# A change to a kernel

A Trainium2 kernel in raw Bass. Each change is traced through the code before it is run; then its result is given, and at the end why.

## The inputs

From the reference program:

~~~python
D_MODEL = 1024
BATCH = 1
SEQ = 512
DEPTH = 1
NSA_HEADS = 8
NSA_KV_GROUPS = 2
NSA_HEAD_DIM = 64
CMP_LEN = 32
CMP_STRIDE = 16
CMP_HIDDEN = 128
SLC_LEN = 64
N_SELECT = 16
WINDOW = 512
Q_BLOCK = 128
FORCE_SCORE = 1e4
HGRN_HEADS = 4
HGRN_KEY_DIM = 128
HGRN_VAL_DIM = 128
HGRN_CHUNK = 64
D_FF = -(-8 * D_MODEL // (3 * 256)) * 256
RMS_EPS = 1e-6
NSA_WIDTH = NSA_HEADS * NSA_HEAD_DIM
NSA_KV_WIDTH = NSA_KV_GROUPS * NSA_HEAD_DIM
HGRN_KEY_WIDTH = HGRN_HEADS * HGRN_KEY_DIM
HGRN_VAL_WIDTH = HGRN_HEADS * HGRN_VAL_DIM
MIX_WIDTH = NSA_WIDTH + HGRN_VAL_WIDTH
IN_SIZES = (NSA_WIDTH,) + (NSA_KV_WIDTH,) * 6 + (3 * NSA_HEADS, HGRN_KEY_WIDTH, HGRN_KEY_WIDTH, HGRN_VAL_WIDTH, HGRN_VAL_WIDTH)
IN_WIDTH = sum(IN_SIZES)
DEPTH_2 = 2
CHUNK = 64
EPS = 1e-6
ROPE_THETA = 10000.0
SB_HEAD_DIM = 64
SB_WIDTH = D_MODEL // 2
SB_HEADS = SB_WIDTH // SB_HEAD_DIM
DF_HEAD_DIM = 64
DF_WIDTH = D_MODEL - SB_WIDTH
DF_HEADS = DF_WIDTH // (2 * DF_HEAD_DIM)
D_FF_2 = 4 * D_MODEL
def setup_inputs(seed=0):
    out = dict(first_inputs(seed))
    for name, value in second_inputs(seed + 1).items():
        if name != "x":
            out[name + "_2"] = value
    return out
def setup_inputs(seed=0):
    import zlib
    import numpy as np
    out = dict(_drawn_inputs(seed))
    spreads = {}
    factors = {'norm_mix': 3.627,
     'q_norm': 8.0,
     'k_norm': 8.0,
     'hgrn_o_norm': 6.555,
     'norm_ffn': 3.841,
     'attn_norm_2': 5.419,
     'subln_norm_2': 64.0,
     'lam_q2_2': 29.674,
     'mlp_norm_2': 11.608,
     'final_norm_2': 8.019,
     'lam_q1_2': 4.921,
     'lam_k1_2': 5.487}
    for name, (base, spread) in spreads.items():
        noise = np.random.default_rng([zlib.crc32(name.encode()), seed]).standard_normal(out[name].shape)
        drawn = base * np.exp(spread * noise) if base else spread * noise
        out[name] = jnp.asarray(drawn.astype(out[name].dtype))
    for name, factor in factors.items():
        out[name] = (out[name] * factor).astype(out[name].dtype)
    return out
~~~

## The kernel

This version passes the check below. Parts that the changes do not touch are left out, as marked.

~~~python
import math
from contextlib import ExitStack
import numpy as np
import concourse.bass as bass
from concourse import mybir
F32 = mybir.dt.float32
F32R = mybir.dt.float32r
BF16 = mybir.dt.bfloat16
I32 = mybir.dt.int32
ALU = mybir.AluOpType
ACT = mybir.ActivationFunctionType
AX = mybir.AxisListType
# ... lines 13 to 15 left out
P3 = ((0, 0), (0, 1), (1, 0))
class Idle:
    def then_inc(self, sem, by):
        return self
# ... lines 20 to 28 left out
    def wait_ge(self, sem, v):
        if v > self.past.get(str(sem), 0):
            self.past[str(sem)] = v
            self.eng.wait_ge(sem, v)
# ... lines 33 to 45 left out
    def copyA(self, out, in_):
        return self.eng.activation(out, in_, ACT.Copy)
    def copyV(self, out, in_):
        return self.eng.tensor_copy(out, in_)
    def tt(self, out, a, b, op):
        return self.eng.tensor_tensor(out, a, b, op)
# ... lines 52 to 58 left out
        return self.eng.tensor_reduce(out, a, AX.X, op, negate=negate)
# ... lines 60 to 72 left out
LATENCY = {"PE": 0.2, "ACT": 0.14, "DVE": 0.12, "POOL": 0.1, "SP": 4.0, "FREE": 0.0}
class Plan:
    def __init__(self, T):
        self.T, self.steps, self.rings, self.last = T, {}, {}, {}
    def ring(self, name, n, *first):
        self.rings[name] = (n, [first] * n)
    def add(self, key, eng, dur, *after, seq=None, pri=5, take=(), lat=None):
        if seq is not None:
            after = after + ((self.last[seq],) if seq in self.last else ())
            self.last[seq] = key
        assert key not in self.steps, key
        self.steps[key] = (eng, dur, tuple(a for a in after if a is not None), pri, take, LATENCY[eng] if lat is None else lat)
    def run(self, start):
        T, end = self.T, {}
        free = {e: start for e in LATENCY}
# ... lines 88 to 91 left out
        for n, (key, (eng, dur, after, pri, take, lat)) in enumerate(self.steps.items()):
# ... lines 93 to 98 left out
        while True:
# ... lines 100 to 113 left out
            t, _, _, key, eng = best
            _, dur, _, _, take, lat = self.steps[key]
# ... lines 116 to 118 left out
            for name, until in take:
                n, slots = self.rings[name]
# ... lines 121 to 133 left out
        self.items = items
# ... lines 135 to 141 left out
        before, self.out[i] = self.out[i], release
# ... lines 143 to 153 left out
def decoder_program(nc, x_d, norm_mix, w_in, q_norm, k_norm, cmp_pos_k, cmp_pos_v, cmp_k_w1, cmp_k_w2,
# ... lines 155 to 170 left out
    NR, NS = 4, 4
# ... lines 172 to 191 left out
    hT = (r.t("hTh", [128, 8, 512], F32R), r.t("hTl", [128, 8, 512], F32R))
    r = Region(RAW0, SP0)
    raw = [r.t("raw%d" % i, [128, 1024]) for i in range(NR)]
    r = Region(SP0, TMP0)
    whi = [r.t("whi%d" % i, [128, 1024], F32R) for i in range(NS)]
    wlo = [r.t("wlo%d" % i, [128, 1024], F32R) for i in range(NS)]
    r = Region(TMP0, X0)
    quad = r.t("htmp", [128, 4, 512])
# ... lines 200 to 203 left out
    us = [(r.t("uh%d" % i, [128, 512], F32R), r.t("ul%d" % i, [128, 512], F32R)) for i in range(4)]
    gtmp = [r.t("gtmp%d" % i, [128, 512]) for i in range(3)]
# ... lines 206 to 282 left out
    ps = [es.enter_context(nc.psum_tensor("ps%d" % i, [128, 512], F32)) for i in range(8)]
    def f32(ap):
        return ap.bitcast(F32)
# ... lines 286 to 288 left out
    def cols(w, segs, order=range(4)):
# ... lines 290 to 320 left out
    def doubles(nk):
        odd = nk // 2 % 2
        return [(0, 1)] * odd + [(p, 2) for p in range(odd, nk // 2, 2)]
# ... lines 324 to 333 left out
    U = {}
    w_ins, w_outs = (w_in[0], w_in_2[0], w_in_2[1]), (w_out[0], w_o_2[0], w_o_2[1])
    for m in range(3):
        for name, _, _, segs in (IN2 if m else IN1):
# ... lines 338 to 349 left out
    T = {}
    U_last, U_mm = {}, {}
    NG = {m: 8 if m else 11 for m in range(3)}
    NK = {m: 32 if m else 22 for m in range(3)}
    BANK = dict(P1=(4, 5), P5=(6, 7), P6=(2, 3), P7=(0, 1), P2=(4, 2), P3=(5, 3), P4=(6, 7))
    ONE, TWO = ("P7", "P1"), ("P6", "P5")
    UPB = ((2, 3, 6, 7), (0, 1, 4, 5))
    def a_order(m):
# ... lines 358 to 364 stand in the diff
        ds = doubles(NK[m])
        order = []
        for p, n in ds[:-1]:
# ... lines 368 to 374 stand in the diff
            if p <= q < p + n:
                return p, n, first
            first += n + 1
# ... lines 378 to 394 stand in the diff
    def dV(n):
        return 0.08 + 0.00104 * n
    def dG(n):
        return 0.28 + 0.0017 * n
    def nsa_items():
        items = []
        for qi in range(4):
            nh = (4, 2, 2, 2)[qi]
            for g in range(2):
                items.append(dict(kind="cmp", qi=qi, g=g, nh=4, c0=0, m=32, first=True, last=False))
# ... lines 405 to 422 left out
    def late_items():
        items = []
# ... lines 425 to 434 left out
    def stick_items():
        items = []
# ... lines 437 to 445 left out
        return sum(N for _, _, N in part) if len(part[0]) == 3 else 128 * sum(len(ts) for _, ts in part)
# ... lines 447 to 471 left out
        for name, kind, ni, segs in (IN2 if m else IN1):
# ... lines 473 to 496 left out
        for name, kind, i, n, used, j in pieces_in(m):
# ... lines 498 to 528 left out
    def units_used(m):
        used = {}
        for name, kind, ni, segs in (IN2 if m else IN1):
# ... lines 532 to 541 left out
    def plan_first():
        P = Plan(T)
# ... lines 544 to 549 left out
        used = units_used(0)
# ... lines 551 to 582 left out
        for kind in ("q", "kv"):
# ... lines 584 to 649 left out
        for it in NSA:
            i, qi, g, N, nh = it["i"], it["qi"], it["g"], it["N"], it["nh"]
            np_ = len(it["parts"])
# ... lines 653 to 689 left out
    def plan_late(m, start):
        P = Plan(T)
        for name, n in (("T", 4), ("O", 2), ("G", 2), ("p2", 4), ("t2", 2)):
            P.ring(name, n)
        used = units_used(m)
        plan_weights(P, U["in", m, "D0"], len(used), lambda i: used[i])
        key = "a%d" % m
# ... lines 697 to 746 left out
        kept = []
# ... lines 748 to 774 left out
    def ffn_times(m, t):
        def chunk(key, unit, mm=None):
# ... lines 777 to 786 left out
        for g in range(NG[m]):
# ... lines 788 to 793 left out
        for p in range(NK[m] // 2):
            T["uS", m, p] = max(T["u", m, 2 * p], T["u", m, 2 * p + 1]) + 0.1
        for i in range(U["up", m, 1], U["dn", m]):
            T["whi", i] = T["used", i - NS] - 0.1
            T["wlo", i] = T["whi", i] + 1.2
# ... lines 799 to 821 stand in the diff
            P.add(("sw", (m, p)), "DVE", 0.38 * k, ("ul", (m, "W", doubles(NK[m])[n - 2][0])) if n >= 2 else ("ul", (m, "Y", np_ - 1)), pri=3)
# ... lines 823 to 830 stand in the diff
            P.add(("xadd", ("dn", m, 2 * r, 1, "U2")), "DVE", 0.66, ("cP", ("P7", m, 1)), seq="xs", pri=6)
            P.add(("xadd", ("U3", m, r)), "DVE", 0.66, seq="xs", pri=6)
            P.add(("xadd", ("dn", m, 2 * r + 1, 1, "U3")), "DVE", 1.2, seq="xs", pri=6)
# ... lines 834 to 840 stand in the diff
        return P
    narrow = {U["dB", 0] + 1}
    for m in range(3):
        for p, M, r in a_order(m):
            U_mm[a_unit(m, p, M)] = ("dn", m, "A", p, M, r)
        for q, M, r in b_order(m):
            U_mm[b_unit(m, q, M)] = ("dn", m, "B", q, M, r)
    jobs = []
    def job_times(m):
        n = (19, 12, 12)[m]
        todo = [(f, p) for f in range(3) for p in range(NK[f] // 2)][len(jobs):len(jobs) + n]
# ... lines 852 to 861 left out
    P = plan_first()
# ... lines 863 to 867 left out
        P = plan_down(m)
# ... lines 869 to 880 left out
    def up(name, key=None, by=1):
        count[name] = count.get(name, 0) + by
        if key is not None:
            assert state["emit"] or (name, key) not in table, (name, key)
            table[name, key] = count[name]
        return sems.get(name, name), by
    def at(name, key):
        if state["emit"]:
            return sems[name], table[name, key]
        return name, 0
    def cell(m, key, n):
        if (m, key) not in cells:
# ... lines 893 to 899 left out
    def ncell(key, t, j=0):
# ... lines 901 to 918 left out
        key = (m, name, i)
# ... lines 920 to 943 left out
    STEPS = [(h, lv) for h in range(4) for lv in range(-1, 10)]
    SQ = [("hq", h) for h in range(4)] + [("q", t) for t in range(4)] + [("kv", t) for t in range(4)] + \
         [("fin", qi, g) for qi in range(4) for g in range(2)]
    def totals(h, lv):
# ... lines 948 to 953 stand in the diff
        return v.rearrange("p (r a n) -> p a r n", a=2, n=128)[:, a]
    def s_of(i, n):
        return sdif[i][:, 0:n, :, :].rearrange("p c r n -> p (c r n)")
    def sp_program(sp):
        def weights():
            for i, (nk, n, pieces) in enumerate(plan):
                yield (0.15, 0.35, 0.45, 0.65)[i] if i < NR else T["raw", i]
                if i >= NR:
                    sp.wait_ge(*at("wlo", i - NR))
                for k in needs.get(i, ()):
                    sp.wait_ge(*at("tst%d" % q_of[k], k))
                dst = raw[i % NR][:, 0:nk * n].rearrange("p (k n) -> p k n", k=nk)
                for j, (o, c, src) in enumerate(pieces):
                    sp.dma(dst[:, :, o:o + c], src).then_inc(*up("raw%d" % (i % NR), i if j == len(pieces) - 1 else None, 16))
# ... lines 968 to 1042 left out
    def pe_program(pe):
        tring, fring, oring = Ring([4, 5, 2, 3, 6]), Ring([4, 5]), Ring([7])
        def gemm_in(m):
            key = "a%d" % m if m else "n1"
            order = [(c[0], c[2]) for c in chunks(m)]
# ... lines 1048 to 1073 left out
        def gemm_out(m):
            mk = "m%d" % m
            order = [(t, half, 0) for half in range(2) for t in range(4)] + [(t, half, 1) for t in range(4) for half in range(2)]
            used = [c for c in chunks(m)]
            before = {c[4] % 2: ev(m, c[0], c[2]) for c in used[-2:]}
            for n, (t, half, part) in enumerate(order):
                b = n % 2
                bank_of["op", m, t, half, part] = b
                for ji, j in enumerate((2, 3) if part == 0 else (0, 1)):
# ... lines 1083 to 1093 left out
                    pe.wait_ge(*at("wlo", unit))
# ... lines 1095 to 1099 left out
        def gemm_up(m):
            key = "f%d" % m
            for g in range(NG[m]):
                B = UPB[g % 2]
                for part in range(2 if g == 0 else 1):
                    lo, hi = (256 * part, 256 * part + 256) if g == 0 else (0, 512)
                    for j in range(4):
                        for i in range(4):
# ... lines 1108 to 1114 left out
                            pe.wait_ge(*at("wlo", unit))
# ... lines 1116 to 1123 left out
                                    pe.wait_ge(*at("hTl", (key, 3, 1)))
                            for kk in range(2):
                                for a, c in P3:
                                    ins = pe.mm(ps[b][:, lo:hi], (whi, wlo)[a][unit % NS][:, 512 * kk + 128 * i:512 * kk + 128 * i + 128],
# ... lines 1128 to 1134 stand in the diff
                pe.wait_ge(*at("wlo", unit))
                y = M in ("P5", "P7")
                pe.wait_ge(*at("ul", (m, "Y" if y else "X", p)))
                if p == 0:
# ... lines 1139 to 1145 stand in the diff
                    ins = pe.mm(ps[b][:, :], st[a][:, c0:c0 + 128], (whi, wlo)[c][unit % NS][:, w0:w0 + 512], p == 0 and (a, c) == (0, 0), p == np_ - 1 and a == 1)
                ins.then_inc(*up("mm", ("dn", m, "A", p, M, r)))
            for q, M, r in b_order(m):
                yield T["dn", m, "B", q, M, r]
                p, n, _ = of_double(m, q)
                unit, b = b_unit(m, q, M), BANK[M][r]
                pe.wait_ge(*at("wlo", unit))
# ... lines 1153 to 1159 stand in the diff
                    ins = pe.mm(ps[b][:, :], st[a][:, c0:c0 + 128], (whi, wlo)[c][unit % NS][:, w0:w0 + 512], q == 0 and (a, c) == (0, 0), q == np_ - 1 and a == 1)
                ins.then_inc(*up("mm", ("dn", m, "B", q, M, r)))
        def norm(key):
            for t in range(4):
# ... lines 1164 to 1184 left out
        def mix_tiles(m):
# ... lines 1186 to 1572 left out
                 mix_tiles(0), gemm_out(0), norm("f0"), gemm_up(0), gemm_down(0)]
# ... lines 1574 to 1577 left out
    def act_program(act):
# ... lines 1579 to 1588 left out
        def norm(key):
            for t in range(4):
                yield T["sq", (key, t)]
                h = norm_buf(key, t)
                if t >= 2 and key != "n1":
                    act.wait_ge(*(at("out%d" % (t - 2), (t - 2, 1)) if key == "z" else at("ntr", (key, t - 2, 1))))
                for done in x_ready(key)(t):
                    act.wait_ge(*at(*done))
                act.act(h[:, :], x[:, t, :], ACT.Square, acc=ncell(key, t)).then_inc(*up("sq", (key, t)))
        def norm_hi(key):
            for t in range(4):
                for half in range(2):
                    yield T["hTh", (key, t, half)]
                    act.wait_ge(*at("ntr", (key, t, half)))
                    src = ps[bank("n", key, t, half)][:, :].rearrange("p (k n) -> p k n", k=4)
                    act.copyA(hT[0][:, 4 * half:4 * half + 4, 128 * t:128 * t + 128], src).then_inc(*up("hTh", (key, t, half)))
        def mix_tiles(m):
            mk = "m%d" % m
            for t in range(4):
                for j in (2, 3):
                    yield T["mTh", (mk, t, j)]
                    act.wait_ge(*at("mtr", (m, t, j)))
                    act.wait_ge(*at("mm", ("in",) + let_go(m, t, j)))
                    src = ps[bank("mT", m, t, j)][:, 0:256].rearrange("p (k n) -> p k n", k=2)
                    act.copyA(hT[0][:, 2 * j:2 * j + 2, 128 * t:128 * t + 128], src).then_inc(*up("mTh", (mk, t, j)))
        def mix_straight(m):
            mk = "m%d" % m
            for t, j in straight(m):
                yield T["mSh", (mk, t, j)]
                act.wait_ge(*(at("fS", (m, j // 2, t, j % 2)) if m else at("fin", (t, j))))
                act.wait_ge(*at("mm", LAST_IN[m] if m else ("in",) + let_go(0, t, j)))
                if m:
                    act.copyA(hT[0][:, j, 256 * t:256 * t + 256], buf(("st", m, t, j), stS[0])[:, :]).then_inc(*up("mSh", (mk, t, j)))
                else:
                    act.copyA(hT[0][:, 2 * j:2 * j + 2, 128 * t:128 * t + 128],
                              mixLT[:, 2 * j:2 * j + 2, 128 * t:128 * t + 128]).then_inc(*up("mSh", (mk, t, j)))
# ... lines 1625 to 1765 left out
        def nsa_exp():
# ... lines 1767 to 1787 left out
        def nsa_hi():
            for it in NSA:
                for pi, (b0, b1) in enumerate(it["parts"]):
                    yield T["pth", (it["i"], pi)]
                    i, m, w = it["i"], it["m"], 128 * (b1 - b0)
                    pair, before = tring.take(("npv", (i, pi)))
                    buf_of["t1", i, pi] = pair
                    for done in before:
                        act.wait_ge(*at(*done))
                    act.wait_ge(*at("ptr", (i, pi)))
                    act.copyA(pair[0][0:m, 0:w], ps[bank("nt", i, pi)][0:m, 0:w]).then_inc(*up("pth", (i, pi)))
        def nsa_fin():
            for it in NSA:
                if it["last"]:
                    qi, g = it["qi"], it["g"]
                    yield T["fc", (qi, g)]
                    sq_free(("fin", qi, g))
                    act.wait_ge(*at("npv", (it["i"], len(it["parts"]) - 1)))
                    act.copyA(sqt[0:64, :], ps[bank("o", qi, g)][64:128, :]).then_inc(*up("fc", (qi, g)))
# ... lines 1807 to 1839 left out
        def late_exp(m):
# ... lines 1841 to 1857 left out
            order = [(lring.n + i) % 4 for i in range(4)]
# ... lines 1859 to 1876 left out
        def late_copy(m):
            for it in LATE:
                i = it["i"]
                if i % 3:
# ... lines 1881 to 1885 left out
                    act.copyA(t2[i % 2][:, 0:w], ps[bank("lt", m, i)][:, 0:w]).then_inc(*up("ltA", (m, i)))
        def stick_copy(m):
# ... lines 1888 to 1890 left out
            for it in STICK:
                for u_, part in enumerate(it["units"]):
# ... lines 1893 to 1899 left out
                    act.copyA(pair[0][:, 0:w], ps[bank("lt", k)][:, 0:w]).then_inc(*up("lth", k))
# ... lines 1901 to 1910 left out
        def stick_fin(m):
            done = ("skt", (m, 1, 3))
            for it in STICK:
                if it["last"]:
# ... lines 1915 to 1919 left out
                    act.copyA(sqS[0:64, :], ps[bank("lo", fin)][64:128, :]).then_inc(*up("fC", fin))
        def up_evac(m):
            for g in range(NG[m]):
                for i in range(2 if m == 0 else 4):
                    k = ("up", m, 0, 1, i, 3) if g == 0 else ("up", m, g, i, 3)
                    yield T[k] + CH + 0.05
                    s, before = gring.take(("ueV", (0, g, i + 2)) if m == 0 else ("uP", (m, 4 * g + i)))
                    buf_of["gt", m, g, i] = s
                    for done in before:
# ... lines 1929 to 1974 stand in the diff
            act.copyA(identR[:, :], ident[:, :]).then_inc(*up("idA", "R"))
            act.copyA(identB[:, :], ident[:, :]).then_inc(*up("idA", "B"))
            yield T["evV", (0, "hi", 1)] + 1.0
            act.wait_ge(*at("lb", 0))
            act.act(cst[:, 16:24], cst[:, 16:24], ACT.Exp).then_inc(*up("ce", 0))
            yield T["evV", (0, "hi", 1)] + 3.0
# ... lines 1981 to 1990 stand in the diff
        stage = Ring(stS)
        def weights():
            for i, (nk, n, _) in enumerate(plan):
                yield T["wlo", i]
                dve.wait_ge(*at("whi", i))
                w = nk * n
                dve.tt(wlo[i % NS][:, 0:w], raw[i % NR][:, 0:w], f32(whi[i % NS][:, 0:w]), ALU.subtract).then_inc(*up("wlo", i))
        def norm(key):
            for t in range(4):
                yield T["nrm", (key, t)]
                dve.wait_ge(*at("rs", (key, t)))
                dve.wait_ge(*at("g", key))
                for done in x_ready(key)(t):
                    dve.wait_ge(*at(*done))
                h, c = norm_buf(key, t), ncell(key, t)
                for half in range(2):
                    o = slice(512 * half, 512 * half + 512)
                    ins = dve.stt(h[:, o], x[:, t, o], c, gbc[:, o], ALU.mult, ALU.mult)
                    ins.then_inc(*(up("fin_", (t, half)) if key == "z" else up("nrm", (key, t, half))))
        def norm_lo(key):
            for t in range(4):
                for half in range(2):
# ... lines 2013 to 2016 left out
                    dve.tt(hT[1][o], src, f32(hT[0][o]), ALU.subtract).then_inc(*up("hTl", (key, t, half)))
        def mix_tiles(m):
            mk = "m%d" % m
            for t in range(4):
                for j in (2, 3):
                    yield T["mTl", (mk, t, j)]
                    dve.wait_ge(*at("mTh", (mk, t, j)))
                    src = ps[bank("mT", m, t, j)][:, 0:256].rearrange("p (k n) -> p k n", k=2)
                    o = (slice(None), slice(2 * j, 2 * j + 2), slice(128 * t, 128 * t + 128))
                    dve.tt(hT[1][o], src, f32(hT[0][o]), ALU.subtract).then_inc(*up("mTl", (mk, t, j)))
        def out_add(m):
            for t, half, part in [(t, half, 0) for half in range(2) for t in range(4)] + [(t, half, 1) for t in range(4) for half in range(2)]:
# ... lines 2029 to 2036 left out
                xs = x[:, t, 512 * half:512 * half + 512]
                dve.tt(xs, ps[bank("op", m, t, half, part)][:, :], xs, ALU.add).then_inc(*up("xadd", ("op", m, t, half, part)))
        def down_add(m):
            np_ = NK[m] // 2
            for r in range(2):
# ... lines 2042 to 2057 stand in the diff
                yield T["xadd", ("dn", m, t, 1, "U2")]
                dve.wait_ge(*at("xadd", ("op", m, t, 1, 1)))
                dve.wait_ge(*at("xadd", ("U2", m, r)))
                xs = x[:, t, 512:1024]
                dve.tt(xs, xs, quad[:, r, :], ALU.add).then_inc(*up("xadd", ("dn", m, t, 1, "U2")))
                yield T["xadd", ("U3", m, r)]
                dve.wait_ge(*at("cP", ("P7", m, r)))
                dve.wait_ge(*at("xadd", ("dn", m, t, 1, "U2")))
                dve.tt(quad[:, r, :], quad[:, r, :], gtmp[r][:, :], ALU.add).then_inc(*up("xadd", ("U3", m, r)))
# ... lines 2067 to 2069 left out
                xs = x[:, t + 1, :].rearrange("p (c n) -> p c n", c=2)
                dve.tt(xs, xs, bc(quad[:, r, :], 1, [128, 2, 512]), ALU.add).then_inc(*up("xadd", ("dn", m, t + 1, 1, "U3")))
                yield T["xadd", ("dn", m, t + 1, 1)]
                dve.wait_ge(*at("cP", ("P5", m, r)))
                dve.wait_ge(*at("xadd", ("dn", m, t + 1, 1, "U3")))
                xs = x[:, t:t + 2, 512:1024]
                dve.tt(xs, xs, bc(quad[:, 2 + r, :], 1, [128, 2, 512]), ALU.add).then_inc(*up("xadd", ("dn", m, t + 1, 1)))
            for r in range(2):
                t = 2 * r
                for M, tile, half, before in (("P2", t, 0, ("dn", m, t, 0, "P1")), ("P3", t, 1, ("dn", m, t + 1, 1)), ("P4", t + 1, 0, ("dn", m, t + 1, 1, "U3"))):
                    yield T["xadd", ("dn", m, tile, half)]
                    dve.wait_ge(*at("xadd", before))
                    dve.wait_ge(*at("mm", ("dn", m, "B", np_ - 1, M, r)))
                    xs = x[:, tile, 512 * half:512 * half + 512]
                    dve.tt(xs, xs, ps[BANK[M][r]][:, :], ALU.subtract if M == "P4" else ALU.add).then_inc(*up("xadd", ("dn", m, tile, half)))
        def weight_sums():
            for m, k, q in jobs:
# ... lines 2087 to 2089 left out
                dve.tt(v[:, 3, :], v[:, 3, :], v[:, 1, :], ALU.subtract).then_inc(*up("tsum", (k, "a")))
                yield T["ts", k] + 0.75
                dve.wait_ge(*at("tsum", (k, "a")))
                dve.tt(v[:, 1, :], v[:, 1, :], v[:, 0, :], ALU.subtract).then_inc(*up("tsum", (k, "b")))
# ... lines 2094 to 2098 left out
                dve.tt(v[:, 2, :], v[:, 0, :], v[:, 2, :], ALU.subtract).then_inc(*up("tsum", k))
        def evac1():
            for name, kind, i, n, used in chunks(0):
# ... lines 2102 to 2106 left out
                if name == "hi":
                    dve.wait_ge(*at("mm", ("in", 0, name, i, 3)))
                    dve.copyV(hv[:, i, :], ps[b][:, :]).then_inc(*up("evV", key))
# ... lines 2110 to 2363 left out
        def nsa_fin():
# ... lines 2365 to 2435 left out
        def late_weight(m):
            for it in LATE:
# ... lines 2438 to 2441 left out
                zc, c, Z = cell(m, ("zc", i), 2 * nh), cell(m, ("c", i), nh), cell(m, ("Z", half, qi), 2)
# ... lines 2443 to 2474 left out
        def stick_copy(m):
            for it in STICK:
                for u_, part in enumerate(it["units"]):
# ... lines 2478 to 2481 left out
                    dve.tt(lo[:, 0:w], ps[bank("lt", k)][:, 0:w], f32(hi[:, 0:w]), ALU.subtract).then_inc(*up("ltl", k))
        def late_fin(m):
            for it in LATE:
                if it["last"]:
                    half, qi, i = it["half"], it["qi"], it["i"]
                    yield T["fO", (m, half, qi)]
                    Z, c = cell(m, ("Z", half, qi), 2), cell(m, ("fc", half, qi), 2)
                    out = mixR2[:, qi, 256 * half:256 * half + 256].rearrange("p (h d) -> p h d", h=2)
                    dve.wait_ge(*at("lzt", (m, i)))
                    dve.recip(Z, Z).then_inc(*up("fz", (m, half, qi)))
# ... lines 2492 to 2504 left out
        def stick_fin(m):
            yield T["in", (m, "D0", 0, 0)]
            stage.reset(("fr", (m, 1, 3)))
            for it in STICK:
                if it["last"]:
                    fin, t, kt = (m,) + it["fin"], it["pair"], 2 * it["half"] + it["h"] // 2
                    yield T["fS", fin]
                    st, before = stage.take(("mSl", ("m%d" % m, t, kt)))
# ... lines 2513 to 2520 left out
        def up_evac(m):
            if m == 0:
                for g in range(NG[0]):
                    for i in range(2, 4):
                        k = ("up", 0, 0, 1, i, 3) if g == 0 else ("up", 0, g, i, 3)
                        yield T[k] + CH + 0.1
                        dve.wait_ge(*at("ueA", (0, g, i - 2)))
                        dve.wait_ge(*at("mm", k))
                        dve.tt(u[:, 2 * g + i - 2, :], ps[bank("up", 0, g, i)][:, :], buf(("gt", 0, g, i - 2), gtmp[0])[:, :],
                               ALU.mult).then_inc(*up("ueV", (0, g, i)))
        def u_basis(m):
            for p in range(NK[m] // 2):
                yield T["uS", m, p]
                for k in (2 * p, 2 * p + 1):
                    dve.wait_ge(*at(*u_ready(m, k)))
                a11, a21 = half_of(u[:, 2 * p, :], 0), half_of(u[:, 2 * p, :], 1)
                dve.tt(a21, a21, a11, ALU.subtract).then_inc(*up("uS", (m, p, "a")))
# ... lines 2538 to 2549 stand in the diff
                a11, s2 = half_of(u[:, 2 * p, :], 0), half_of(u[:, 2 * p, :], 1)
                dve.wait_ge(*at("uS", (m, p)))
                if p >= 2:
# ... lines 2553 to 2571 stand in the diff
                yield T["sw", (m, p)]
                dve.wait_ge(*(at("ul", (m, "W", ds[i - 2][0])) if i >= 2 else at("ul", (m, "Y", NK[m] // 2 - 1))))
# ... lines 2574 to 2588 stand in the diff
            dve.wait_ge(*at("c", "all"))
            dve.tt(cst[:, 24:28], l0, l1, ALU.max).then_inc(*up("lbx", 0))
            dve.wait_ge(*at("lbx", 0))
            dve.tt(l0, l0, cst[:, 24:28], ALU.subtract)
            dve.tt(l1, l1, cst[:, 24:28], ALU.subtract).then_inc(*up("lb", 0))
# ... lines 2594 to 2615 left out
            dve.tt(cst[:, 12:14], cst[:, 26:28], cst[:, 24:26], ALU.subtract).then_inc(*up("lbx", 5))
# ... lines 2617 to 2621 left out
                 compress(), hgrn(), hgrn_taken(), nsa_max(), nsa_weight(), nsa_lo(), nsa_fin(), mix_tiles(0), out_add(0), norm("f0"), norm_lo("f0"), up_evac(0),
# ... lines 2623 to 2628 left out
    def pool_program(pool):
# ... lines 2630 to 2635 left out
        def norm(key):
            for t in range(4):
                yield T["rs", (key, t)]
                pool.wait_ge(*at("sq", (key, t)))
                rsqrt(ncell(key, t), 1.0 / 1024, (key, t))
# ... lines 2641 to 2733 left out
        def mix_straight(m):
            mk = "m%d" % m
            for t, j in straight(m):
                yield T["mSl", (mk, t, j)]
                pool.wait_ge(*at("mSh", (mk, t, j)))
                if m:
                    o = (slice(None), j, slice(256 * t, 256 * t + 256))
                    pool.tt(hT[1][o], buf(("st", m, t, j), stS[0])[:, :], f32(hT[0][o]), ALU.subtract).then_inc(*up("mSl", (mk, t, j)))
                else:
                    o = (slice(None), slice(2 * j, 2 * j + 2), slice(128 * t, 128 * t + 128))
                    pool.tt(hT[1][o], mixLT[o], f32(hT[0][o]), ALU.subtract).then_inc(*up("mSl", (mk, t, j)))
# ... lines 2745 to 2767 left out
        def up_evac(m):
            for g in range(NG[m]):
                for i in range(4):
                    k = ("up", m, 0, 1, i, 3) if g == 0 else ("up", m, g, i, 3)
                    yield T[k] + CH + 0.8
                    s = buf(("gt", m, g, i), gtmp[0])
                    pool.wait_ge(*at("ueA", (m, g, i)))
                    if g == NG[m] - 1 and i == 0:
                        pool.wait_ge(*at("tst1", last_jobs(m)[1][0]))
                    pool.tt(u[:, 4 * g + i, :], s[:, :], s[:, :], ALU.mult).then_inc(*up("uP", (m, 4 * g + i)))
# ... lines 2778 to 2787 left out
    with es:
# ... lines 2789 to 2792 left out
        def _(eng):
            pe_program(Lane(eng))
        @block.scalar
        def _(eng):
            act_program(Lane(eng))
        @block.vector
        def _(eng):
            dve_program(Lane(eng))
        @block.gpsimd
        def _(eng):
            pool_program(Lane(eng))
        @block.sync
        def _(eng):
# ... lines 2806 to 2820 left out
def kernel(**inputs):
# ... lines 2822 to 2828 left out
    for name in _INS:
        a = _np.ascontiguousarray(inputs[name])
        arrays[f"in_{name}_dram"] = a
        args.append(nc.dram_tensor(f"in_{name}_dram", a.shape, _mybir.dt.from_np(a.dtype), kind="ExternalInput").ap())
    for i, (shape, dtype) in enumerate(_OUTS):
        dt = _mybir.dt.from_np(_np.dtype(dtype))
        args.append(nc.dram_tensor(f"out_{i}_dram", shape, dt, kind="ExternalOutput").ap())
# ... lines 2836 to 2839 left out
~~~

## The check

Each version is built for the chip and then run in the instruction-level simulator with its race detector on. The run must end, and the outputs must be finite and agree with the reference within bounds. A version can fail by a data race, a semaphore race, a deadlock, NaN or inf, wrong values, a read of memory that it has not written, or a refusal by the build. The simulator fills memory that was never written with NaN and refuses most reads of bytes that still belong to an earlier tile.

## Change 1, to the kernel above

~~~diff
--- before.py
+++ after.py
@@ -358,7 +358,9 @@
         np_ = NK[m] // 2
         steady = TWO + ONE if m else ONE + TWO
         order = [(p, M, r) for p in range(np_ - 2) for M in steady for r in range(2)]
-        return order + [(p, M, r) for M in ("P1", "P6", "P5", "P7") for r in range(2) for p in (np_ - 2, np_ - 1)]
+        order += [(np_ - 2, M, r) for M in ("P5", "P7") for r in range(2)]
+        order += [(p, M, r) for M in ("P1", "P6") for r in range(2) for p in (np_ - 2, np_ - 1)]
+        return order + [(np_ - 1, M, r) for M in ("P5", "P7") for r in range(2)]
     def a_unit(m, p, M):
         return U["dn", m] + 2 * p + ((M in TWO) if m == 0 else (M in ONE))
     def b_order(m):
@@ -368,7 +370,9 @@
             order += [(q, M, r) for q in range(p, p + n) for M in ("P2", "P3") for r in range(2)]
             order += [(q, "P4", r) for q in range(p, p + n) for r in range(2)]
         p, n = ds[-1]
-        return order + [(q, M, r) for r in range(2) for M in ("P2", "P3", "P4") for q in range(p, p + n)]
+        for r in range(2):
+            order += [(q, M, r) for q in range(p, p + n) for M in ("P2", "P3")] + [(q, "P4", r) for q in range(p, p + n)]
+        return order
     def of_double(m, q):
         first = U["dB", m]
         for p, n in doubles(NK[m]):
@@ -378,17 +382,20 @@
     def b_unit(m, q, M):
         p, n, first = of_double(m, q)
         return first + n if M == "P4" else first + q - p
-    def b_slots(m):
-        order, slots = [], {}
-        np_ = NK[m] // 2
-        free = [(2 * ((np_ - 2 + j) % 2) + y, ("dn", m, "A", np_ - 1, "P7" if y else "P6", 1)) for y in range(2) for j in range(2)]
-        for p, n in doubles(NK[m]):
-            order += [("Z", q) for q in range(p, p + n)] + [("W", p)]
-        uses = {}
-        for q, M, r in b_order(m):
-            uses["W" if M == "P3" else "Z", of_double(m, q)[0] if M == "P3" else q] = ("dn", m, "B", q, M, r)
-        for i, key in enumerate(order):
-            slots[key] = (free[i % 4][0], free[i][1] if i < 4 else uses[order[i - 4]])
+    def token_slots(m):
+        uses, items = {}, []
+        steps = [(("X" if M in ("P1", "P6") else "Y", p), ("dn", m, "A", p, M, r)) for p, M, r in a_order(m)]
+        steps += [(("W", of_double(m, q)[0]) if M == "P3" else ("Z", q), ("dn", m, "B", q, M, r)) for q, M, r in b_order(m)]
+        for n, (item, key) in enumerate(steps):
+            if item not in uses:
+                items.append(item)
+            uses[item] = (n, key)
+        free, slots = {i: (-1, None) for i in range(12)}, {}
+        for item in items:
+            edge = item in (("X", 0), ("Y", 0), ("X", 1), ("Y", 1)) or item[0] in "ZW" and of_double(m, item[1])[0] == doubles(NK[m])[-1][0]
+            s = min(range(4 if edge else 12), key=lambda i: (free[i][0], i))
+            slots[item] = (s, free[s][1] or (("up", m, NG[m] - 1, 3, 3) if s >= 4 else None))
+            free[s] = uses[item]
         return slots
     def dA(n):
         return 0.07 + 0.00084 * n
@@ -799,23 +806,22 @@
             T["raw", i] = T["wlo", i - NR] + 1.3
     def plan_down(m):
         P = Plan(T)
-        np_ = NK[m] // 2
+        np_, slots = NK[m] // 2, token_slots(m)
         for i in range(U["dn", m], U["end", m]):
-            P.add(("raw", i), "SP", 0.3, ("wlo", i - NR), seq="raw", lat=4.2)
-            P.add(("whi", i), "ACT", 0.7 if i in narrow else 1.02, ("raw", i), ("used", i - NS), seq="whi", pri=1)
+            P.add(("raw", i), "SP", 0.3, ("wlo", i - NR), seq="raw", lat=0.0)
+            P.add(("land", i), "FREE", 0.0, ("raw", i), lat=4.4)
+            P.add(("whi", i), "ACT", 0.7 if i in narrow else 1.02, ("land", i), ("used", i - NS), seq="whi", pri=1)
             P.add(("wlo", i), "DVE", 0.7 if i in narrow else 1.18, ("whi", i), seq="wlo", pri=1)
             P.add(("used", i), "FREE", 0.0, U_mm[i])
         def split(key, *ready):
             P.add(("uh", key), "ACT", 0.5, *ready, pri=2)
             P.add(("ul", key), "DVE", 0.65, ("uh", key), pri=2)
         for p in range(np_):
-            before = [("dn", m, "A", p - 2, M, 1) for M in ("P1", "P6", "P5", "P7")] if p >= 2 else [None] * 4
-            split((m, "X", p), ("uS", m, p), before[0], before[1])
+            split((m, "X", p), ("uS", m, p), slots["X", p][1])
             P.add(("sd", (m, p)), "DVE", 0.78, ("uS", m, p), ("ul", (m, "Y", p - 2)) if p >= 2 else None, pri=2)
-            split((m, "Y", p), ("sd", (m, p)), before[2], before[3])
+            split((m, "Y", p), ("sd", (m, p)), slots["Y", p][1])
         for p, M, r in a_order(m):
-            P.add(("dn", m, "A", p, M, r), "PE", 0.681, ("wlo", a_unit(m, p, M)), ("ul", (m, "X" if M in ("P1", "P6") else "Y", p)), ("upend", m), seq="dn")
-        slots = b_slots(m)
+            P.add(("dn", m, "A", p, M, r), "PE", 0.681, ("wlo", a_unit(m, p, M)), ("ul", (m, "X" if M in ("P1", "P6") else "Y", p)), ("upend", m), seq="dn", lat=0.0)
         for n, (p, k) in enumerate(doubles(NK[m])):
             for q in range(p, p + k):
                 split((m, "Z", q), slots["Z", q][1])
@@ -823,8 +829,9 @@
             split((m, "W", p), ("sw", (m, p)), slots["W", p][1])
         for r in range(2):
             done = [("dn", m, "A", np_ - 1, M, r) for M in ("P1", "P6", "P5", "P7")]
-            P.add(("xadd", ("dn", m, 2 * r, 0, "P1")), "DVE", 0.66, done[0], seq="xs", pri=1)
-            P.add(("xadd", ("U2", m, r)), "DVE", 0.66, done[1], seq="xs", pri=1)
+            P.add(("xadd", ("dn", m, 2 * r, 0, "P1")), "DVE", 0.66, ("cP", ("P1", m, r)), seq="xs", pri=1)
+            P.add(("xadd", ("U2", m, r)), "DVE", 0.66, done[1], ("cP", ("P1", m, r)), seq="xs", pri=1)
+            P.add(("cP", ("P1", m, r)), "ACT", 0.52, done[0], pri=1)
             P.add(("cP", ("P5", m, r)), "ACT", 0.52, done[2], pri=1)
             P.add(("cP", ("P7", m, r)), "ACT", 0.52, done[3], pri=1)
         for r in range(2):
@@ -834,7 +841,7 @@
             P.add(("xadd", ("dn", m, 2 * r + 1, 1)), "DVE", 1.2, seq="xs", pri=6)
         for n, (q, M, r) in enumerate(b_order(m)):
             P.add(("dn", m, "B", q, M, r), "PE", 0.681, ("wlo", b_unit(m, q, M)), ("ul", (m, "W", of_double(m, q)[0]) if M == "P3" else (m, "Z", q)),
-                  (("cP", ("P5", m, r)) if M == "P4" else ("xadd", ("U2", m, 0 if M == "P2" else 1))) if q == 0 else None, seq="dn")
+                  (("cP", ("P5", m, r)) if M == "P4" else ("xadd", ("U2", m, 0 if M == "P2" else 1))) if q == 0 else None, seq="dn", lat=0.0)
         for r in range(2):
             for M, t, half in (("P2", 2 * r, 0), ("P3", 2 * r, 1), ("P4", 2 * r + 1, 0)):
                 P.add(("xadd", ("dn", m, t, half)), "DVE", 0.66, ("dn", m, "B", np_ - 1, M, r), seq="xs", pri=1)
@@ -948,6 +955,11 @@
         if lv < 2:
             return hT1[:, :] if lv else hf[:, h, :]
         return hf[:, h, 256 - (1024 >> lv):256 - (512 >> lv)]
+    def us_(s):
+        return us[s] if s < 4 else (hT[0][:, s - 4, :], hT[1][:, s - 4, :])
+    def token_keys(m):
+        pairs, twos = list(range(NK[m] // 2)), [p for p, _ in doubles(NK[m])]
+        return [("X", pairs), ("Y", pairs), ("Z", pairs), ("W", twos)]
     def last_jobs(m):
         return [[(k, q) for m_, k, q in jobs if m_ == m and q == slot][-1] for slot in range(2)]
     def half_of(v, a):
@@ -1128,7 +1140,7 @@
                                                 hT[c][:, 2 * j + kk, lo:hi], (j, kk, a, c, part) == (0, 0, 0, 0, 0), (j, kk, a) == (3, 1, 1))
                             ins.then_inc(*up("mm", k))
         def gemm_down(m):
-            np_, slots = NK[m] // 2, b_slots(m)
+            np_, slots = NK[m] // 2, token_slots(m)
             for p, M, r in a_order(m):
                 yield T["dn", m, "A", p, M, r]
                 unit, b = a_unit(m, p, M), BANK[M][r]
@@ -1139,7 +1151,7 @@
                     for g in (NG[m] - 2, NG[m] - 1):
                         if b in UPB[g % 2]:
                             pe.wait_ge(*at(*uev(m, g, UPB[g % 2].index(b))))
-                st = us[2 * (p % 2) + y]
+                st = us_(slots["Y" if y else "X", p][0])
                 c0 = (256 * (M == "P7") + 128 * r) if y else (256 * r + 128 * (M == "P6"))
                 w0 = 512 * (M in ("P5", "P7"))
                 for a, c in P3:
@@ -1153,7 +1165,7 @@
                 pe.wait_ge(*at("ul", (m, "W", p) if M == "P3" else (m, "Z", q)))
                 if q == 0:
                     pe.wait_ge(*(at("cP", ("P5", m, r)) if M == "P4" else at("xadd", ("U2", m, 0 if M == "P2" else 1))))
-                st = us[slots["W", p][0] if M == "P3" else slots["Z", q][0]]
+                st = us_(slots["W", p][0] if M == "P3" else slots["Z", q][0])
                 c0 = 256 * (q - p) + 128 * r if M == "P3" else 256 * r + 128 * (M == "P4")
                 w0 = 512 * (q - p) if M == "P4" else 512 * (M == "P3")
                 for a, c in P3:
@@ -1929,46 +1941,27 @@
                         act.wait_ge(*at(*done))
                     act.wait_ge(*at("mm", k))
                     act.act(s[:, :], ps[bank("up", m, g, i)][:, :], ACT.Relu if m else ACT.Silu).then_inc(*up("ueA", (m, g, i)))
-        def u_hi(m):
-            for p in range(NK[m] // 2):
-                yield T["uh", (m, "X", p)]
-                act.wait_ge(*at("uS", (m, p)))
-                if p >= 2:
-                    act.wait_ge(*at("mm", ("dn", m, "A", p - 2, "P1", 1)))
-                    act.wait_ge(*at("mm", ("dn", m, "A", p - 2, "P6", 1)))
-                act.copyA(us[2 * (p % 2)][0][:, :], u[:, 2 * p, :]).then_inc(*up("uh", (m, "X", p)))
-        def u_sum_hi(m):
-            for p in range(NK[m] // 2):
-                yield T["uh", (m, "Y", p)]
-                act.wait_ge(*at("sd", (m, p)))
-                if p >= 2:
-                    act.wait_ge(*at("mm", ("dn", m, "A", p - 2, "P5", 1)))
-                    act.wait_ge(*at("mm", ("dn", m, "A", p - 2, "P7", 1)))
-                act.copyA(us[2 * (p % 2) + 1][0][:, :], s_of(p % 2, 2)).then_inc(*up("uh", (m, "Y", p)))
-        def u_hi_b(m):
-            slots = b_slots(m)
-            for q in range(NK[m] // 2):
-                yield T["uh", (m, "Z", q)]
-                s, before = slots["Z", q]
-                act.wait_ge(*at("uS", (m, q)))
-                act.wait_ge(*at("mm", before))
-                act.copyA(us[s][0][:, :], u[:, 2 * q + 1, :]).then_inc(*up("uh", (m, "Z", q)))
-        def u_sum_hi_b(m):
-            slots = b_slots(m)
-            for i, (p, n) in enumerate(doubles(NK[m])):
-                yield T["uh", (m, "W", p)]
-                s, before = slots["W", p]
-                act.wait_ge(*at("sw", (m, p)))
-                act.wait_ge(*at("mm", before))
-                act.copyA(us[s][0][:, 0:256 * n], s_of(i % 2, n)).then_inc(*up("uh", (m, "W", p)))
+        def u_hi(m, kind, keys):
+            slots = token_slots(m)
+            for i, k in enumerate(keys):
+                yield T["uh", (m, kind, k)]
+                s, before = slots[kind, k]
+                act.wait_ge(*(at("uS", (m, k)) if kind in "XZ" else at("sd" if kind == "Y" else "sw", (m, k))))
+                if before:
+                    act.wait_ge(*at("mm", before))
+                n = doubles(NK[m])[i][1] if kind == "W" else 2
+                src = u[:, 2 * k + (kind == "Z"), :] if kind in "XZ" else s_of(i % 2, n)
+                act.copyA(us_(s)[0][:, 0:256 * n], src).then_inc(*up("uh", (m, kind, k)))
+        def down_tokens(m):
+            return [u_hi(m, kind, keys) for kind, keys in token_keys(m)] + [kept(m)]
         def kept(m):
-            for M in ("P5", "P7"):
+            for M in ("P1", "P5", "P7"):
                 for r in range(2):
                     yield T["cP", (M, m, r)]
                     act.wait_ge(*at("mm", ("dn", m, "A", NK[m] // 2 - 1, M, r)))
                     for k, q in last_jobs(m):
                         act.wait_ge(*at("tst%d" % q, k))
-                    act.copyA(quad[:, 2 + r, :] if M == "P5" else gtmp[r][:, :], ps[BANK[M][r]][:, :]).then_inc(*up("cP", (M, m, r)))
+                    act.copyA(gtmp[r][:, :] if M == "P7" else quad[:, 2 * (M == "P5") + r, :], ps[BANK[M][r]][:, :]).then_inc(*up("cP", (M, m, r)))
         def start():
             yield T["hTh", ("n1", 3, 1)] + 2.0
             act.wait_ge(*at("id", "ident"))
@@ -1981,10 +1974,10 @@
             act.wait_ge(*at("lam", "s"))
             act.act(cst[:, 24:28], cst[:, 24:28], ACT.Exp).then_inc(*up("ce", 1))
         parts = [weights(), start(), norm("n1"), norm_hi("n1"), evac1(), prep("q"), prep_copy("q"), prep("kv"), prep_copy("kv"), compress(), hgrn_kept(), hgrn(),
-                 nsa_exp(), nsa_hi(), nsa_fin(), mix_tiles(0), mix_straight(0), norm("f0"), norm_hi("f0"), up_evac(0), u_hi(0), u_sum_hi(0), u_hi_b(0), u_sum_hi_b(0), kept(0)]
+                 nsa_exp(), nsa_hi(), nsa_fin(), mix_tiles(0), mix_straight(0), norm("f0"), norm_hi("f0"), up_evac(0)] + down_tokens(0)
         for m in (1, 2):
             parts += [norm("a%d" % m), norm_hi("a%d" % m), evac2(m), stack(m), late_exp(m), late_copy(m), late_fin(m), stick_copy(m), stick_fin(m), mix_tiles(m),
-                      mix_straight(m), norm("f%d" % m), norm_hi("f%d" % m), up_evac(m), u_hi(m), u_sum_hi(m), u_hi_b(m), u_sum_hi_b(m), kept(m)]
+                      mix_straight(m), norm("f%d" % m), norm_hi("f%d" % m), up_evac(m)] + down_tokens(m)
         parts.append(norm("z"))
         in_time(*parts)
     def dve_program(dve):
@@ -2042,16 +2035,12 @@
                 t = 2 * r
                 yield T["xadd", ("dn", m, t, 0, "P1")]
                 dve.wait_ge(*at("xadd", ("op", m, t, 0, 1)))
-                dve.wait_ge(*at("mm", ("dn", m, "A", np_ - 1, "P1", r)))
+                dve.wait_ge(*at("cP", ("P1", m, r)))
                 xs = x[:, t, 0:512]
-                dve.tt(xs, ps[BANK["P1"][r]][:, :], xs, ALU.add).then_inc(*up("xadd", ("dn", m, t, 0, "P1")))
-                yield T["xadd", ("U2", m, r)] - 0.05
-                dve.copyV(quad[:, r, :], ps[BANK["P1"][r]][:, :]).then_inc(*up("xadd", ("c", m, r)))
+                dve.tt(xs, xs, quad[:, r, :], ALU.add).then_inc(*up("xadd", ("dn", m, t, 0, "P1")))
                 yield T["xadd", ("U2", m, r)]
                 dve.wait_ge(*at("mm", ("dn", m, "A", np_ - 1, "P6", r)))
-                dve.wait_ge(*at("xadd", ("c", m, r)))
-                for k, q in last_jobs(m):
-                    dve.wait_ge(*at("tst%d" % q, k))
+                dve.wait_ge(*at("xadd", ("dn", m, t, 0, "P1")))
                 dve.tt(quad[:, r, :], ps[BANK["P6"][r]][:, :], quad[:, r, :], ALU.add).then_inc(*up("xadd", ("U2", m, r)))
             for r in range(2):
                 t = 2 * r
@@ -2538,12 +2527,15 @@
                 yield T["uS", m, p] + 0.45
                 dve.wait_ge(*at("uS", (m, p, "a")))
                 dve.tt(a21, a21, half_of(u[:, 2 * p + 1, :], 1), ALU.add).then_inc(*up("uS", (m, p)))
-        def u_lo(m):
-            for p in range(NK[m] // 2):
-                yield T["ul", (m, "X", p)]
-                dve.wait_ge(*at("uh", (m, "X", p)))
-                st = us[2 * (p % 2)]
-                dve.tt(st[1][:, :], u[:, 2 * p, :], f32(st[0][:, :]), ALU.subtract).then_inc(*up("ul", (m, "X", p)))
+        def u_lo(m, kind, keys):
+            slots = token_slots(m)
+            for i, k in enumerate(keys):
+                yield T["ul", (m, kind, k)]
+                st = us_(slots[kind, k][0])
+                n = doubles(NK[m])[i][1] if kind == "W" else 2
+                src = u[:, 2 * k + (kind == "Z"), :] if kind in "XZ" else s_of(i % 2, n)
+                dve.wait_ge(*at("uh", (m, kind, k)))
+                dve.tt(st[1][:, 0:256 * n], src, f32(st[0][:, 0:256 * n]), ALU.subtract).then_inc(*up("ul", (m, kind, k)))
         def u_sums(m):
             for p in range(NK[m] // 2):
                 yield T["sd", (m, p)]
@@ -2553,19 +2545,6 @@
                     dve.wait_ge(*at("ul", (m, "Y", p - 2)))
                 dve.tt(sdif[p % 2][:, 0, :, :], s2, a11, ALU.add)
                 dve.tt(sdif[p % 2][:, 1, :, :], half_of(u[:, 2 * p + 1, :], 1), s2, ALU.subtract).then_inc(*up("sd", (m, p)))
-        def u_sum_lo(m):
-            for p in range(NK[m] // 2):
-                yield T["ul", (m, "Y", p)]
-                dve.wait_ge(*at("uh", (m, "Y", p)))
-                st = us[2 * (p % 2) + 1]
-                dve.tt(st[1][:, :], s_of(p % 2, 2), f32(st[0][:, :]), ALU.subtract).then_inc(*up("ul", (m, "Y", p)))
-        def u_lo_b(m):
-            slots = b_slots(m)
-            for q in range(NK[m] // 2):
-                yield T["ul", (m, "Z", q)]
-                st = us[slots["Z", q][0]]
-                dve.wait_ge(*at("uh", (m, "Z", q)))
-                dve.tt(st[1][:, :], u[:, 2 * q + 1, :], f32(st[0][:, :]), ALU.subtract).then_inc(*up("ul", (m, "Z", q)))
         def u_sums_b(m):
             ds = doubles(NK[m])
             for i, (p, n) in enumerate(ds):
@@ -2574,15 +2553,8 @@
                 for q in range(p, p + n):
                     ins = dve.tt(sdif[i % 2][:, q - p, :, :], half_of(u[:, 2 * q + 1, :], 0), half_of(u[:, 2 * q, :], 1), ALU.subtract)
                 ins.then_inc(*up("sw", (m, p)))
-        def u_sum_lo_b(m):
-            slots = b_slots(m)
-            for i, (p, n) in enumerate(doubles(NK[m])):
-                yield T["ul", (m, "W", p)]
-                st = us[slots["W", p][0]]
-                dve.wait_ge(*at("uh", (m, "W", p)))
-                dve.tt(st[1][:, 0:256 * n], s_of(i % 2, n), f32(st[0][:, 0:256 * n]), ALU.subtract).then_inc(*up("ul", (m, "W", p)))
         def down_tokens(m):
-            return [u_basis(m), u_lo(m), u_sums(m), u_sum_lo(m), u_lo_b(m), u_sums_b(m), u_sum_lo_b(m)]
+            return [u_basis(m), u_sums(m), u_sums_b(m)] + [u_lo(m, kind, keys) for kind, keys in token_keys(m)]
         def start():
             yield T["evV", (0, "hi", 1)] + 0.1
             l0, l1 = cst[:, 16:20], cst[:, 20:24]
~~~

### Trace

1. Hunks in order.
 - `a_order`: reorders the last two pairs of phase A.
 - `b_order`: reorders the last double.
 - `token_slots` replaces `b_slots`: 12 stationary slots instead of 4.
 - `plan_down`: takes dependences from the slots, splits off a `land` step, sets PE latency 0, and adds a `cP` step for P1.
 - `us_` and `token_keys`: slots 4 to 11 are `hT[0][:, s - 4, :]` and `hT[1][:, s - 4, :]`.
 - `gemm_down`: operands come through `us_`.
 - ACT: one `u_hi` for the four kinds; `kept` also copies P1 into `quad[:, r, :]`.
 - DVE: `u_lo` merged; `down_add` reads P1 from `quad`; the `copyV` and its `("c", m, r)` increment are gone, as are the `tst` waits before U2.

2. Accumulation order in A. With m = 0, np_ = 11. The tail is (9,P5),(9,P7) for both r, then P1 r0 for p = 9, 10, then r1, P6 likewise, then (10,P5),(10,P7). Each bank still receives p = 0 first (`p == 0 and (a, c) == (0, 0)`) and p = 10 last (`p == np_ - 1 and a == 1`). P1, P5, P6 and P7 occupy banks 4/5, 6/7, 2/3 and 0/1, so no two open groups share one.

3. Weight ring of 4 in that tail. Offsets for m = 0 are 2p for P7/P1 and 2p+1 for P6/P5, so the tail uses the four units 18, 19, 20, 21. That is exactly NS = 4. Unit 21 takes the place of 17 (p = 8), finished before the tail. The first B unit replaces 18, last read by (9,P1,r1), which waits for nothing in B. `U_mm` is rebuilt by walking the new `a_order`, so the last user is right. No cycle here.

4. B tail. For each r: P2, P3 of q = p, P2, P3 of p+1, then P4 twice. The stop flag is at q = np_ - 1, still last per bank. Units are first, first+1 and first+2, three of four. The bank waits at q == 0 are untouched.

5. Slots by hand, m = 0. ONE comes first, so items appear as Y0, X0, Y1, X1: edge items, in slots 0, 1, 2, 3 with no wait. Y2, X2, Y3, X3, Y4, X4, Y5, X5 take 4 to 11, each with `before = ("up", 0, 10, 3, 3)`. Y6 then takes the slot with the smallest last use, slot 1 of X0 (X ends on P6, before Y ends on P5), and X6 takes Y0's slot. Middle and late trips: at most four A items are live at the tail and three per double in B, so the chosen slot's last use always lies before the new item's first use in PE order. The last double may use only 0 to 3; earlier doubles are contiguous and finished by then, so its three items find released slots.

6. Does writing `hT` race with `gemm_up`, which reads all of it? The writer does `act.wait_ge(*at("mm", before))`. Key `("up", m, g, i, 3)` is the one `up_evac` waits on, and i = 3, j = 3 is the last in `for j` / `for i` of the last g. The Trainium skill's TensorE page says matmuls start and complete in program order, so that count covers every earlier read. The low half is written by DVE after `at("uh", (m, kind, k))`, inheriting it. Closed.

7. Does the next layer's `norm_hi` overwrite `hT` while B still reads it? With r = 0 of the last double finished, tile 0 of x can be normalised while r = 1 still runs. `norm_hi` waits only on `ntr`. The matmuls of r = 1 in the last double read Z and W, and the `edge` test confines them to `us[0..3]`. Everything using slots 4 to 11 precedes the last double in PE order, and tile 0 needs `("dn", m, "B", np_ - 1, "P2", 0)` through `xadd`. The exact list in `x_ready` is left out, but it must name a finished x tile. This restriction closes the hazard.

8. Reuse of a slot. `before` is the last matmul using the old item, and PE had waited on its `ul`, so DVE's read of the high half is ordered too. For W, `n` comes from `doubles(NK[m])[i][1]` and `s_of(i % 2, n)`, the same parity that `u_sums_b` writes; Y uses i = k, matching `sdif[p % 2]`. The `sd` and `sw` waits on `ul` remain, so `sdif` is not overwritten early. PE reads for W reach column 256·(q−p)+128r+128, at most 256n.

9. Do the sequential generators agree with the plan? `uh` steps have no `seq`, so T could in principle invert within a kind. Slots are taken by smallest last use globally, so release times rise with each item; an edge item picks from a subset and cannot release earlier than the previous global minimum. `uS` and `sd` times also rise. The plan carries the same slot dependences as the waits. A planned start for `("up", ...)` rather than an end would only move the ACT wait a little early, and that matmul needs weights and evacuations scheduled before it. How `run` looks up outside keys is left out; `T["up", ...]` exists, since `up_evac` reads it.

10. `kept` and `quad`. ACT waits for `("dn", m, "A", np_ - 1, "P1", r)` and the `tst` counts, then writes `quad[:, r, :]`. DVE adds it to x after `cP`, and U2 waits on that add before overwriting the row. The dropped `tst` waits are inherited through `cP`. In `kept`, P1 r0 and r1 come before P5 and P7, matching the new PE tail, so ACT does not stall on a matmul needing a later copy.

11. Banks 4 and 2 for P2 are freed by U2(0), which follows `cP` P1 r0 and itself reads bank 2; banks 5 and 3 for P3 by U2(1). P4 waits on `cP` P5. No bank is touched by two engines unordered.

12. Legality and names. `hT` slices are F32R [128, 512], the type of `us`; ACT and DVE already write such slices, and PE reads `hT` in `gemm_up`. `us_` and `token_keys` are defined in the enclosing scope; ACT's `down_tokens` is called after `kept` exists. `("c", m, r)` and `b_slots` have no printed user left. `land` is a fresh key and `lat=0.0` survives the `is None` test.

13. Forecast: nothing found fails. The riskiest access is the token split into `hT` while the up product and the next norm also use it; the start closes on `("up", m, NG[m] - 1, 3, 3)` and the end on the `edge` rule. Remaining doubt is planned order against hidden parts, which would show as a deadlock, or an unseen alias.

Verdict before the run: it passes the check (chance of passing: 81 in 100).

### Result

The version passed the check. It also gave the right result on a Trainium2 chip.

## Why change 1 passed

A near version failed with a data race:

~~~text
PsumBankConflict: PSUM bank conflict (core 0): Activation READ(ps4) and the earlier DVE READ(ps4) both use PSUM bank 4, partitions 0-31, and nothing orders them: the earlier instruction is DVE instruction #751 and engine Activation is only synchronized with DVE instructions through #749.
Prior Instruction I-15686 : DVE TensorTensor wait:S[s_mm]>=410 out=[dt.float32@x_80_set:[[4096, 128], [1, 512]]] in=[dt.float32@ps4_set:[[512, 128], [1, 512]], dt.float32@x_80_set:[[4096, 128], [1, 512]]] op=AluOpType.add  update:S[s_xadd]++1
[cut]
~~~

From that version to this one:

~~~diff
--- before.py
+++ after.py
@@ -809,6 +809,7 @@
         np_, slots = NK[m] // 2, token_slots(m)
         for i in range(U["dn", m], U["end", m]):
-            P.add(("raw", i), "SP", 0.3, ("wlo", i - NR), seq="raw", lat=4.2)
-            P.add(("whi", i), "ACT", 0.7 if i in narrow else 1.02, ("raw", i), ("used", i - NS), seq="whi", pri=1)
+            P.add(("raw", i), "SP", 0.3, ("wlo", i - NR), seq="raw", lat=0.0)
+            P.add(("land", i), "FREE", 0.0, ("raw", i), lat=4.4)
+            P.add(("whi", i), "ACT", 0.7 if i in narrow else 1.02, ("land", i), ("used", i - NS), seq="whi", pri=1)
             P.add(("wlo", i), "DVE", 0.7 if i in narrow else 1.18, ("whi", i), seq="wlo", pri=1)
             P.add(("used", i), "FREE", 0.0, U_mm[i])
@@ -829,5 +830,5 @@
         for r in range(2):
             done = [("dn", m, "A", np_ - 1, M, r) for M in ("P1", "P6", "P5", "P7")]
-            P.add(("xadd", ("dn", m, 2 * r, 0, "P1")), "DVE", 0.66, done[0], seq="xs", pri=1)
+            P.add(("xadd", ("dn", m, 2 * r, 0, "P1")), "DVE", 0.66, ("cP", ("P1", m, r)), seq="xs", pri=1)
             P.add(("xadd", ("U2", m, r)), "DVE", 0.66, done[1], ("cP", ("P1", m, r)), seq="xs", pri=1)
             P.add(("cP", ("P1", m, r)), "ACT", 0.52, done[0], pri=1)
@@ -2035,10 +2036,10 @@
                 yield T["xadd", ("dn", m, t, 0, "P1")]
                 dve.wait_ge(*at("xadd", ("op", m, t, 0, 1)))
-                dve.wait_ge(*at("mm", ("dn", m, "A", np_ - 1, "P1", r)))
+                dve.wait_ge(*at("cP", ("P1", m, r)))
                 xs = x[:, t, 0:512]
-                dve.tt(xs, ps[BANK["P1"][r]][:, :], xs, ALU.add).then_inc(*up("xadd", ("dn", m, t, 0, "P1")))
+                dve.tt(xs, xs, quad[:, r, :], ALU.add).then_inc(*up("xadd", ("dn", m, t, 0, "P1")))
                 yield T["xadd", ("U2", m, r)]
                 dve.wait_ge(*at("mm", ("dn", m, "A", np_ - 1, "P6", r)))
-                dve.wait_ge(*at("cP", ("P1", m, r)))
+                dve.wait_ge(*at("xadd", ("dn", m, t, 0, "P1")))
                 dve.tt(quad[:, r, :], ps[BANK["P6"][r]][:, :], quad[:, r, :], ALU.add).then_inc(*up("xadd", ("U2", m, r)))
             for r in range(2):
~~~

The easiest break is PSUM bank 4, which holds P1 for r = 0 (`P1=(4, 5)`). The change makes ACT copy P1 out of it: `kept` waits on the last P1 matmul and runs `act.copyA(...)` into `quad[:, r, :]`. DVE also needs P1 for x.

In the near version DVE waited on that same matmul (`at("mm", ("dn", m, "A", np_ - 1, "P1", r))`) and read `ps[BANK["P1"][r]]` itself. Both readers hung on one matmul and neither on the other. The message names this pair: a DVE TensorTensor add on ps4 into x behind `S[s_mm]>=410`, and an Activation read of ps4.

Here DVE runs `dve.wait_ge(*at("cP", ("P1", m, r)))` and adds `quad[:, r, :]`, so ACT is the only engine that reads P1 from the bank. The next writer, P2, waits on `("U2", m, 0)`, which waits on the x add, which waits on the copy. The same chain keeps U2 from overwriting `quad` before the add has read it. In the kernel before the change, the add and the `copyV` of bank 4 were both on DVE, so no second engine read P1 there.

The deciding rule is in the message and on the Trainium skill's PSUM page: two engines may not access one bank and quadrant at once, two reads included.

The trace in hindsight. The forecast was right. Step 10 decided it: ACT copies P1, DVE adds `quad` only "after `cP`", and U2 waits on that add. Step 11 carries the order on to P2. Neither names the ACT and DVE double read of bank 4 that the near version shows; step 13 ranks the `hT` split as riskier.

Recounted: tail units 18 to 21, Y2 to X5 in slots 4 to 11, Y6 in slot 1, X6 in slot 0.

Step 9 left open how `run` treats the outside key `("up", ...)`, and step 7 rested on the left-out `x_ready`. The pass settles the doubts about a planned-order deadlock and an unseen alias for this build; the separate chip run gave the right result.

To carry over. When a copy of a PSUM bank moves to another engine, check every remaining reader of that bank in the quadrants that the copy reads: each must be ordered against the copy, or wait for it and read the copied data, since two reads of one bank and quadrant by different engines that are ordered only after the same matmul already conflict.
